# A change to a kernel

A Trainium2 kernel in raw Bass. Each change is traced through the code before it is run; then its result is given, and at the end why.

## The inputs

From the reference program:

~~~python
D_MODEL = 1024
BATCH = 1
SEQ = 256
DEPTH = 2
HEAD_DIM = 64
BLOCK_Q = 128
ROPE_THETA = 10000.0
RMS_EPS = 1e-6
NEG_INF = -1e30
D_FF = 2816
NSA_HEADS = 8
NSA_KV_HEADS = 2
CMP_BLOCK = 32
CMP_STRIDE = 16
CMP_HIDDEN = 256
SLC_BLOCK = 64
N_SELECT = 16
NSA_WINDOW = 512
FORCE_SCORE = 1e9
SWA_HEADS = 8
SWA_KV_HEADS = 2
SWA_WINDOW = 128
FOX_HEADS = 8
MLA_HEADS = 8
MLA_Q_RANK = 256
MLA_KV_RANK = 128
MLA_NOPE_DIM = 64
MLA_ROPE_DIM = 32
MLA_V_DIM = 64
NSA_Q_COLS = NSA_HEADS * HEAD_DIM
NSA_KV_COLS = NSA_KV_HEADS * HEAD_DIM
NSA_GATE_COLS = 3 * NSA_HEADS
SWA_Q_COLS = SWA_HEADS * HEAD_DIM
SWA_KV_COLS = SWA_KV_HEADS * HEAD_DIM
EVEN_SPLITS = (NSA_Q_COLS,) + (NSA_KV_COLS,) * 6 + (NSA_GATE_COLS, SWA_Q_COLS, SWA_KV_COLS, SWA_KV_COLS)
EVEN_IN_COLS = sum(EVEN_SPLITS)
EVEN_OUT_COLS = NSA_Q_COLS + SWA_Q_COLS
FOX_COLS = FOX_HEADS * HEAD_DIM
ODD_SPLITS = (FOX_COLS, FOX_COLS, FOX_COLS, FOX_HEADS, MLA_Q_RANK, MLA_KV_RANK, MLA_ROPE_DIM)
~~~

The reference program's inputs, by name, type and shape:

~~~text
x: float32 [1, 256, 1024]
l0_ffn1_norm: float32 [1024]
l0_ffn1_w_gate: float32 [1024, 2816]
l0_ffn1_w_up: float32 [1024, 2816]
l0_ffn1_w_down: float32 [2816, 1024]
l0_mix_norm: float32 [1024]
l0_w_in: float32 [1024, 2072]
l0_nsa_gate_b: float32 [24]
l0_nsa_q_norm: float32 [64]
l0_nsa_kc_norm: float32 [64]
l0_nsa_ks_norm: float32 [64]
l0_nsa_kw_norm: float32 [64]
l0_cmp_pos_k: float32 [32, 64]
l0_cmp_pos_v: float32 [32, 64]
l0_cmpk_w1: float32 [2048, 256]
l0_cmpk_w2: float32 [256, 64]
l0_cmpv_w1: float32 [2048, 256]
l0_cmpv_w2: float32 [256, 64]
l0_swa_q_norm: float32 [64]
l0_swa_k_norm: float32 [64]
l0_swa_sinks: float32 [8]
l0_w_out: float32 [1024, 1024]
l0_ffn2_norm: float32 [1024]
l0_ffn2_w_gate: float32 [1024, 2816]
l0_ffn2_w_up: float32 [1024, 2816]
l0_ffn2_w_down: float32 [2816, 1024]
l1_ffn1_norm: float32 [1024]
l1_ffn1_w_gate: float32 [1024, 2816]
l1_ffn1_w_up: float32 [1024, 2816]
l1_ffn1_w_down: float32 [2816, 1024]
l1_mix_norm: float32 [1024]
l1_w_in: float32 [1024, 1960]
l1_fox_f_bias: float32 [8]
l1_fox_q_norm: float32 [64]
l1_fox_k_norm: float32 [64]
l1_mla_q_a_norm: float32 [256]
l1_mla_w_q_b: float32 [256, 768]
l1_mla_kv_a_norm: float32 [128]
l1_mla_w_kv_b: float32 [128, 1024]
l1_mla_q_norm: float32 [96]
l1_mla_k_norm: float32 [96]
l1_w_out: float32 [1024, 1024]
l1_ffn2_norm: float32 [1024]
l1_ffn2_w_gate: float32 [1024, 2816]
l1_ffn2_w_up: float32 [1024, 2816]
l1_ffn2_w_down: float32 [2816, 1024]
~~~

## The kernel

This version passes the check below. Parts that the changes do not touch are left out, as marked.

~~~python
from contextlib import ExitStack
import numpy as np
import concourse.bass as bass
from concourse import mybir
F32 = mybir.dt.float32
F32R = mybir.dt.float32r
BF16 = mybir.dt.bfloat16
ALU = mybir.AluOpType
ACT = mybir.ActivationFunctionType
AX = mybir.AxisListType
P = 128
SEQ = 256
NT = SEQ // P
D = 1024
DC = D // P
# ... lines 16 to 18 left out
HD = 64
# ... lines 20 to 24 left out
UNIT = 2048
RAW, SPLIT = 3, 6
LEAD = 4
FFN_UNITS = 3 * NSTEP
# ... lines 29 to 35 left out
M1_OUT = len(M1_PROJ) + 2
M1_UNITS = M1_OUT + 4
# ... lines 38 to 42 left out
U_M1 = 3 * FFN_UNITS + M0_UNITS
U_END = 4 * FFN_UNITS + M0_UNITS + M1_UNITS
NORM_FFN = [0, 2, 3, 5]
NORM_M0, NORM_M1 = 1, 4
# ... lines 47 to 49 left out
T_ID, T_TRI, T_CAUSAL, T_BAND = 0, 128, 384, 512
# ... lines 51 to 69 left out
SLC, WIN, SWA, FOX, MLA = range(5)
ATT = [(SLC, 0), (SLC, 1), (WIN, 0), (WIN, 1), (SWA, 0), (SWA, 1), (MLA, 0), (MLA, 1), (FOX, 0), (FOX, 1)]
M0_POOL, M1_POOL = 3, 3
POOL_UNITS = [*range(U_M0 + M0_OUT, U_M0 + M0_OUT + M0_POOL), *range(U_M1 + M1_OUT, U_M1 + M1_OUT + M1_POOL)]
FOX_T_BANK = (6, 7, 1, 3)
JOBS = 3
QK_RING, T_RING, PT_RING = 4, 2, 5
OUT_OF = {2: 0, 3: 1, 4: 2, 5: 3, 6: 4, 7: 5, 8: 6, 9: 7}
M0_CHAINS = [(1, 0, 4, 0, None), (2, 1, 4, 0, None), (8, 1, 2, 1, 0), (9, 2, 2, 2, 1), (10, 3, 4, 3, None), (11, 0, 4, 3, None), (12, 1, 2, 4, 2)]
M0_TJOBS = [(0, "rot"), (0, "gain"), (1, "rot"), (1, "gain"), (2, "rot"), (3, "rot"), (4, "rot"), (5, "rot"), (6, "rot")]
M1_CHAINS = [("cq", 0, 1), ("ckv", 0, 1), ("q", 0, 2), ("mq", 0, 3), ("mq", 1, 3), ("q", 1, 4), ("mk", 0, 5), ("k", 0, 6), ("mk", 1, 5), ("k", 1, 7)]
def trunk(nc, A, out):
    ctx = ExitStack()
    with ctx:
        def sem(name):
            return ctx.enter_context(nc.semaphore(name))
# ... lines 86 to 89 left out
        def at(name, shape, dt=F32, offset=None):
            size = int(np.prod(shape[1:])) * (2 if dt == BF16 else 4)
            here = place[0] if offset is None else offset
            if offset is None:
                place[0] = here + (size + 31) // 32 * 32
                assert place[0] <= top, (name, place[0] - top)
            return nc.alloc_sbuf_tensor_at(name, shape, dt, offset=here)
        raw = [at(f"raw{i}", [P, UNIT]) for i in range(RAW)]
        w_at = place[0]
# ... lines 99 to 102 left out
        h_at = place[0]
        h_hi = at("h_hi", [P, DC, SEQ], F32R)
        h_lo = at("h_lo", [P, DC, SEQ], F32R)
        a_at = place[0]
# ... lines 107 to 121 left out
        ident = tab[:, T_ID:T_ID + P]
# ... lines 123 to 129 left out
        prob = [at(f"prob{i}", [P, 512]) for i in range(QK_RING)]
        pT = [at(f"pT{i}", [P, 512]) for i in range(PT_RING)]
        nmax = at("nmax", [P, QK_RING, 4])
        nmax2 = at("nmax2", [P, QK_RING, 4])
        den = at("den", [P, QK_RING, 4])
        den2 = at("den2", [P, QK_RING, 4])
        rden = at("rden", [P, QK_RING, 4])
        gden = at("gden", [P, QK_RING, 4])
        esink = at("esink", [P, QK_RING, 4])
        zsink = at("zsink", [P, QK_RING, 4])
# ... lines 140 to 166 left out
        sq1 = at("sq1", [P, NT, 4 * 96])
        natm = [at(f"natm{i}", [P, NT, 4 * 96]) for i in range(2)]
        r2 = at("r2", [P, NT, 4 * 32])
        assert place[0] <= m_at
        place[0] = m_at
# ... lines 172 to 183 stand in the diff
        kmT = at("kmT", [96, 8, SEQ])
        vf = at("vf", [P, NT, 512])
        negDT = at("negDT", [8, SEQ])
        dnat = at("dnat", [P, NT, 8])
        f_raw = at("f_raw", [P, NT, 8])
        fz = at("fz", [P, 16])
        fa = at("fa", [P, 16])
        fe = at("fe", [P, 16])
        fl = at("fl", [P, 16])
        lf = at("lf", [P, NT, 8])
        vm = at("vm", [P, NT, 8, HD])
# ... lines 195 to 201 stand in the diff
        oA_lo = at("oA_lo", [P, 4, SEQ], F32R, offset=a_at + 4 * SEQ * 4)
        mtab = [at(f"mtab{i}", [P, NT, P], offset=a_at + (4 * i + 3) * SEQ * 4) for i in range(2)]
        a_hi_flat = a_hi[:, :, :, :].rearrange("p a b c -> p (a b c)")
        a_lo_flat = a_lo[:, :, :, :].rearrange("p a b c -> p (a b c)")
        cq_hi, cq_lo = (v[:, 0:512].rearrange("p (c t) -> p c t", c=2) for v in (a_hi_flat, a_lo_flat))
        ckv_hi, ckv_lo = (v[:, 512:768] for v in (a_hi_flat, a_lo_flat))
        ps = ctx.enter_context(nc.psum_tensor("ps", [P, 8, 512], F32))
# ... lines 209 to 216 left out
        unit_done = sem("unit_done")
# ... lines 218 to 223 left out
        hlo_ready = sem("hlo_ready")
# ... lines 225 to 234 left out
        g_step = sem("g_step")
# ... lines 236 to 239 left out
        hrs_ready = sem("hrs_ready")
# ... lines 241 to 244 left out
        hT_ready = sem("hT_ready")
# ... lines 246 to 258 left out
        lc_shift = sem("lc_shift")
        lc_exp = sem("lc_exp")
        pc_ready = sem("pc_ready")
        pcT_done = sem("pcT_done")
# ... lines 263 to 269 stand in the diff
        esink_ready = sem("esink_ready")
        exp_done = sem("exp_done")
        ps_ready = sem("ps_ready")
        pt_done = sem("pt_done")
# ... lines 274 to 301 left out
        def job_heads(j):
            b = j % JOBS
            return j // JOBS, int(b > 0), slice(0, 4) if b == 0 else slice(b - 1, 4, 2)
        def of_heads(sl, g):
            return slice(4 * g + sl.start, 4 * g + 4, sl.step or 1)
# ... lines 307 to 310 left out
        def wait_unit(engine, u, more=0):
# ... lines 312 to 330 left out
        def _(sp):
# ... lines 332 to 340 left out
            def ffn(f):
                u0 = U_FFN[f]
                def gate_up(us, c0, more=0):
                    for n, w in enumerate((gates[f], ups[f])):
                        load(us + n, slot(us + n, UNIT, STEP), w[:, :, bass.ds(c0, STEP)], more).then_inc(raw_loaded[(us + n) % RAW], 16)
# ... lines 346 to 357 left out
                load(u, slot(u, UNIT, D), downs[f][:, 2 * NSTEP - 2:2 * NSTEP, :]).then_inc(raw_loaded[u % RAW], 16)
            def mixer(u0, w_in, spans, others, w_out, order):
# ... lines 360 to 365 left out
                for n, (src, inner) in enumerate(parts):
# ... lines 367 to 370 left out
            mixer(U_M0, A["l0_w_in"], M0_COLS,
                  [(4 + 2 * m + n, (w1[:, 8 * n:8 * n + 8, :], CMPH)) for m, w1 in enumerate((w1k, w1v)) for n in range(2)],
# ... lines 373 to 375 left out
            mixer(U_M1, A["l1_w_in"], M1_COLS,
# ... lines 377 to 380 left out
            for i, (t, c0, c1) in enumerate(X_PARTS):
# ... lines 382 to 385 left out
        def _(pool):
# ... lines 387 to 403 left out
            def split(u):
                s = u % RAW
                pool.wait_ge(raw_loaded[s], 16 * (u // RAW) + 16)
                pool.wait_ge(unit_done, u - (SPLIT - 1))
                link(nc.gpsimd.tensor_copy(w_hi[u % SPLIT][:, :], raw[s][:, :]))
                nc.gpsimd.tensor_tensor(w_lo[u % SPLIT][:, :], raw[s][:, :], w_hi[u % SPLIT][:, :].bitcast(F32), ALU.subtract)\
                    .then_inc(pool_split, 1)
# ... lines 411 to 417 stand in the diff
                    w = h * HD
                    src = nat[n % 2][:, :, 0:w]
                    pool.wait_ge(nat_ready, n + 1)
                    if n:
# ... lines 422 to 424 left out
                    inverse_rms(srs[:, n % 4, :], ssq2[:, n % 4, :], ssq[:, n % 4, :], HD, NT * h, hrs_ready)
                    pool.wait_ge(hn_ready, n + 1)
                    for half in range(2):
                        a, b = (32 * half, 32 - 32 * half)
                        z = heads4(nat[n % 2][:, :, :], h, HD)[:, :, :, b:b + 32]
                        sine = rope_q[rope][:, :, None, HD + a:HD + a + 32].to_broadcast([P, NT, h, 32])
# ... lines 431 to 437 left out
            def mixer1():
                c0 = len(M0_CHAINS)
                m = 0
                for n, (what, part, _) in enumerate(M1_CHAINS):
                    width, cnt = {"cq": (256, 2), "ckv": (P, 2), "q": (HD, 8), "k": (HD, 8), "mq": (96, 8), "mk": (96, 8)}[what]
                    pool.wait_ge(hss_done, c0 + n + 1)
                    inverse_rms(srs[:, n % 4, :], ssq2[:, n % 4, :], ssq[:, n % 4, :], width, cnt, hrs_ready)
                    if what in ("mq", "mk"):
# ... lines 446 to 450 left out
                        for half in range(2):
                            a, b = (16 * half, 16 - 16 * half)
                            sine = mtab[int(what == "mk")][:, :, None, 96 + a:112 + a].to_broadcast([P, NT, 4, 16])
# ... lines 454 to 459 left out
            mixer0()
            for n in range(M0_OUT, M0_OUT + M0_POOL):
                split(U_M0 + n)
            norm(2)
# ... lines 464 to 469 stand in the diff
        @block.scalar
        def _(act):
            def split(u, size=UNIT, i=0):
                s = u % RAW
                act.wait_ge(raw_loaded[s], 32 * i + (16 * ((u - s) // RAW) + 16))
                if u >= SPLIT:
                    act.wait_ge(unit_done, 6 * i + (u - (SPLIT - 1)))
                nc.scalar.activation(w_hi[u % SPLIT][:, 0:size], raw[s][:, 0:size], ACT.Copy).then_inc(hi_ready, 1)
            def copy_half(u):
                act.wait_ge(raw_loaded[u % RAW], 16 * (u // RAW) + 16)
                act.wait_ge(unit_done, u - (SPLIT - 1))
                nc.scalar.activation(w_half0[u % SPLIT][:, :], raw[u % RAW][:, 0:UNIT // 2], ACT.Copy).then_inc(hi_ready, 1)
            def split_list(u0, sizes, n):
                if n < len(sizes):
                    split(u0 + n, sizes[n])
                elif u0 + n < U_END:
# ... lines 486 to 491 left out
            def norm(m):
                for i, (t, c0, c1) in enumerate(X_PARTS):
# ... lines 494 to 502 left out
                for c in range(DC):
# ... lines 504 to 506 left out
                    nc.scalar.activation(h_hi[:, c, :], src, ACT.Copy, scale=gain_col(m, c)).then_inc(hhi_ready, 1)
            def ffn(f, last):
                u0 = U_FFN[f]
                def step(j, js):
                    def next_split(n):
                        us = u0 + 3 * js + 4 + n
                        if not isinstance(j, int):
                            split(us, i=j)
                        elif us < U_END:
# ... lines 516 to 518 left out
                    bank = 4 + 2 * (js % 2)
# ... lines 520 to 523 left out
                    act.wait_ge(unit_done, up)
                    nc.scalar.activation(sg[:, :].rearrange("p (b n) -> p b n", b=2), ps[:, bank:bank + 2, 0:SEQ],
                                         ACT.Silu).then_inc(silu_done, 1)
                    act.wait_ge(mul_done, done)
                    nc.scalar.activation(a_hi[:, js % 2, :, :].rearrange("p b n -> p (b n)"), act_v[:, :],
                                         ACT.Copy).then_inc(ahi_ready, 1)
# ... lines 530 to 532 left out
                with act.Fori(0, n_loop) as i:
                    for half in range(2):
                        step(i, 1 + half)
# ... lines 536 to 538 left out
            def att_exp(j):
                a, qt, hs = job_heads(j)
                kind, g = ATT[a]
                s = j % QK_RING
                act.wait_ge(nmax_ready, j + 1)
                if j >= QK_RING:
                    act.wait_ge(pt_done, j - QK_RING + 1)
                n, keys = (4, P) if qt == 0 else (2, SEQ)
                if kind == SWA:
                    nc.scalar.activation(esink[:, s, 0:n], zsink[:, s, 0:n], ACT.Exp).then_inc(esink_ready, 1)
                for i in range(n):
                    ins = nc.scalar.activation(prob[s][:, i * keys:(i + 1) * keys], ps[:, 2 + s, i * keys:(i + 1) * keys], ACT.Exp,
                                               bias=nmax[:, s, i:i + 1], accum_out=den[:, s, i:i + 1])
                ins.then_inc(exp_done, 1)
            def att_evac(j):
# ... lines 554 to 556 left out
                nc.scalar.activation(pT[j % PT_RING][:, :], ps[:, 6 + j % T_RING, :], ACT.Copy).then_inc(pT_ready, 1)
            def att_out(j):
                e = ends_output(j)
                if e is not None:
                    act.wait_ge(pv_done, j + 1)
                    nc.scalar.activation(o_parts(e)[0].rearrange("p c t -> p (c t)"), ps[:, e % 2, :], ACT.Copy).then_inc(ohi_ready, 1)
            def attention(a0, a1):
                j0, j1 = JOBS * a0, JOBS * a1
                for j in range(j0, j0 + 3):
                    att_exp(j)
                for j in range(j0, j1):
                    att_evac(j)
                    if j > j0:
                        att_out(j - 1)
# ... lines 571 to 585 stand in the diff
                    src = ps[:, bank, :].rearrange("p (t n) -> p t n", t=NT)
                    if n >= 2:
                        act.wait_ge(rot_ready, n - 1)
                    ins = nc.scalar.activation(nat[n % 2][:, :, 0:h * HD], src[:, :, 0:h * HD], ACT.Copy)
                    if value is not None:
                        ins = nc.scalar.activation(vN[value][:, :, :], src[:, :, P:2 * P], ACT.Copy)
# ... lines 592 to 602 left out
                act.wait_ge(unit_done, u0 + 4)
                nc.scalar.activation(gateT[:, :], ps[0:24, 0, 0:SEQ], ACT.Copy).then_inc(gateT_ready, 1)
# ... lines 605 to 614 left out
                act.wait_ge(unit_done, u0 + 8)
# ... lines 616 to 619 left out
                nc.scalar.activation(kcv[:, :], ps[0:NCMP, 4, 0:256], ACT.Copy).then_inc(kcv_ready, 1)
# ... lines 621 to 623 left out
                nc.scalar.activation(kcT[:, :, 0:NCMP], ps[:, 7, 0:32].rearrange("p (g c) -> p g c", g=2)[:, :, 0:NCMP],
                                     ACT.Copy).then_inc(kcT_ready, 1)
# ... lines 626 to 644 left out
            def mixer1():
# ... lines 646 to 649 left out
                def rows_out(n):
                    what, part, u = M1_CHAINS[n]
                    act.wait_ge(unit_done, u0 + u + 1)
# ... lines 653 to 678 left out
                    dst = nat1[{"cq": 3, "ckv": 2, "q": part, "k": 2 + part}[what]]
# ... lines 680 to 684 left out
                    nc.scalar.activation(dst[:, :, 0:w], src[:, :, at_:at_ + w], ACT.Copy).then_inc(bank_free, 1)
                    act.wait_ge(bank_free, free[0])
                    act.wait_ge(hss_done, c0 + n)
                    nc.scalar.activation(sq1[:, :, 0:w], dst[:, :, 0:w], ACT.Square).then_inc(hsq_done, 1)
                def values_out(u):
                    act.wait_ge(unit_done, u0 + u + 1)
# ... lines 691 to 693 left out
                def c_hi(n):
                    act.wait_ge(cT_done, n + 1)
                    if n == 0:
                        c = COLS["l1_mla_q_a_norm"][0]
                        for k in range(2):
                            ins = nc.scalar.activation(cq_hi[:, k, :], ps[:, 2, k * SEQ:(k + 1) * SEQ], ACT.Copy, scale=cols[:, c + k:c + k + 1])
                    else:
                        c = COLS["l1_mla_kv_a_norm"][0]
                        ins = nc.scalar.activation(ckv_hi, ps[:, 3, 0:SEQ], ACT.Copy, scale=cols[:, c:c + 1])
                    ins.then_inc(chi_ready, 1)
                def m_evac(n):
                    act.wait_ge(mT_done, n + 1)
                    dst = (qmT if n < 2 else kmT)[:, 4 * (n % 2):4 * (n % 2) + 4, :]
                    nc.scalar.activation(dst.rearrange("p (b h) t -> p b (h t)", b=2), ps[0:96, 2:4, :], ACT.Copy).then_inc(mT_ready, 1)
# ... lines 708 to 710 left out
                act.wait_ge(unit_done, u0 + 1)
                src = ps[:, 0, :].rearrange("p (t n) -> p t n", t=NT)
                nc.scalar.activation(nat1[3][:, :, 0:248], src[:, :, 8:256], ACT.Copy)
                nc.scalar.activation(f_raw[:, :, :], src[:, :, 0:8], ACT.Copy)
# ... lines 715 to 735 left out
                rows_out(8)
                rows_out(9)
                m_evac(2)
                values_out(8)
                m_evac(3)
# ... lines 741 to 748 stand in the diff
            act.dma_start(ident, A["shape_tables"][:, T_ID:T_ID + P]).then_inc(ident_loaded, 16)
            act.dma_start(par[:, :], A["columns"]).then_inc(par_loaded, 16)
            norm(0)
            act.dma_start(rows[:, :], A["rows"].partition_broadcast(P)).then_inc(rows_loaded, 16)
            act.dma_start(tab[:, P:T_COLS], A["shape_tables"][:, P:T_COLS]).then_inc(rows_loaded, 16)
# ... lines 754 to 756 left out
            nc.scalar.activation(id_b[:, :], ident, ACT.Copy)
            nc.scalar.activation(mask0[:, :], tab[:, T_CAUSAL:T_CAUSAL + P], ACT.Copy)
            nc.scalar.activation(mask1[:, P:2 * P], tab[:, T_CAUSAL:T_CAUSAL + P], ACT.Copy)
            nc.scalar.activation(mask1w[:, P:2 * P], tab[:, T_CAUSAL:T_CAUSAL + P], ACT.Copy)
            nc.scalar.activation(mask1w[:, 0:P], tab[:, T_BAND:T_BAND + P], ACT.Copy).then_inc(cast_ready, 1)
# ... lines 762 to 773 left out
        def _(dve):
# ... lines 775 to 779 left out
            def split(us, size=UNIT, more=0):
                dve.wait_ge(hi_ready, more + (before(us) + 1))
                nc.vector.tensor_tensor(w_lo[us % SPLIT][:, 0:size], raw[us % RAW][:, 0:size],
                                        w_hi[us % SPLIT][:, 0:size].bitcast(F32), ALU.subtract).then_inc(lo_ready, 1)
            def copy_half(u):
                dve.wait_ge(hi_ready, before(u) + 1)
                nc.vector.tensor_copy(w_half1[u % SPLIT][:, :], raw[u % RAW][:, UNIT // 2:UNIT]).then_inc(lo_ready, 1)
            def split_list(u0, sizes, n):
                if n < len(sizes):
                    split(u0 + n, sizes[n])
                elif u0 + n < U_END:
# ... lines 791 to 794 left out
            def norm(m):
                for c in range(DC):
                    dve.wait_ge(hhi_ready, DC * m + 2 * (c // 2) + 2)
                    src = ps[:, T_BANK[m] + c // 2, (c % 2) * SEQ:(c % 2 + 1) * SEQ]
                    nc.vector.scalar_tensor_tensor(out=h_lo[:, c, :], in0=src, scalar=gain_col(m, c), in1=h_hi[:, c, :].bitcast(F32),
                                                   op0=ALU.mult, op1=ALU.subtract).then_inc(hlo_ready, 1)
            def add_to_x(m, bank, scale, last_unit):
                for i, (t, c0, c1) in enumerate(X_PARTS):
                    if i < N_PARTS - 1:
                        dve.wait_ge(acc_ready, (N_PARTS - 1) * m + i + 1)
                    else:
                        dve.wait_ge(unit_done, last_unit + 1)
# ... lines 807 to 811 left out
            def ffn(f, last):
                u0 = U_FFN[f]
                def step(j, js):
# ... lines 815 to 823 left out
                    bank = 4 + 2 * (js % 2)
# ... lines 825 to 830 left out
                    nc.vector.tensor_tensor(act_v[:, :].rearrange("p (b n) -> p b n", b=2), sg[:, :].rearrange("p (b n) -> p b n", b=2),
                                            ps[:, bank:bank + 2, SEQ:2 * SEQ], ALU.mult).then_inc(mul_done, 1)
# ... lines 833 to 845 left out
            def att_max(j):
                a, qt, hs = job_heads(j)
                kind, g = ATT[a]
                s = j % QK_RING
                n = 4 if qt == 0 else 2
                dve.wait_ge(qk_done, j + 1)
                if j >= QK_RING:
                    dve.wait_ge(exp_done, j - QK_RING + 1)
# ... lines 854 to 867 left out
            def att_scale(j):
                a, qt, hs = job_heads(j)
                kind, g = ATT[a]
# ... lines 871 to 885 left out
                nc.vector.tensor_tensor(pr, pr, r[:, s, 0:n, None].to_broadcast([P, n, 512 // n]), ALU.mult).then_inc(ps_ready, 1)
# ... lines 887 to 893 left out
            def attention(a0, a1):
                j0, j1 = JOBS * a0, JOBS * a1
# ... lines 896 to 904 left out
            def mixer0():
# ... lines 906 to 917 left out
                def build_flat():
                    dve.wait_ge(unit_done, u0 + 1)
# ... lines 920 to 930 left out
                def chain(n):
                    u, bank, h, rope, value = M0_CHAINS[n]
# ... lines 933 to 936 left out
                    dve.wait_ge(hrs_ready, n + 1)
# ... lines 938 to 943 left out
                    dst = heads4(t1[n % 2][:, :, :], h, HD)
# ... lines 945 to 959 left out
                def compressed_keys():
# ... lines 961 to 966 left out
                    nc.vector.tensor_tensor(kcd[:, :].rearrange("p (g two d) -> p g two d", g=2, two=2),
                                            kn[:, :, None, :].to_broadcast([NCMP, 2, 2, HD]),
                                            rows[0:NCMP, None, None, c:c + HD].to_broadcast([NCMP, 2, 2, HD]), ALU.mult).then_inc(kcn_ready, 1)
# ... lines 970 to 973 left out
                def compressed_shift():
# ... lines 975 to 979 left out
                    nc.vector.tensor_tensor(lc3, lc3, lc_n[:, :, None].to_broadcast([P, 16, NCMP]), ALU.add).then_inc(lc_shift, 1)
                def compressed_probabilities():
# ... lines 982 to 988 left out
                    nc.vector.tensor_tensor(lc3, lc3, lc_r[:, :, None].to_broadcast([P, 16, NCMP]), ALU.mult).then_inc(pc_ready, 1)
# ... lines 990 to 1025 left out
            def mixer1():
# ... lines 1027 to 1040 left out
                def sums(n):
                    what, part, _ = M1_CHAINS[n]
                    dve.wait_ge(hsq_done, c0 + n + 1)
                    if what in ("cq", "ckv"):
                        w = 256 if what == "cq" else P
                        dst, src = ssq[:, n % 4, 0:NT], sq1[:, :, 0:w]
                    else:
                        w = 96 if what in ("mq", "mk") else HD
                        dst, src = ssq[:, n % 4, :].rearrange("p (t h) -> p t h", t=NT), heads4(sq1[:, :, 0:4 * w], 4, w)
                    nc.vector.tensor_reduce(dst, src, AX.X, ALU.add).then_inc(hss_done, 1)
                def scaled(n):
                    what, part, _ = M1_CHAINS[n]
                    dve.wait_ge(hrs_ready, c0 + n + 1)
                    if what in ("cq", "ckv"):
                        w = 256 if what == "cq" else P
                        z = chain_rows(n)[:, :, 0:w]
                        nc.vector.tensor_tensor(z, z, srs[:, n % 4, 0:NT, None].to_broadcast([P, NT, w]), ALU.mult).then_inc(rot_ready, 1)
# ... lines 1058 to 1067 left out
                    nc.vector.tensor_tensor(z, z, g[:, None, None, :].to_broadcast([P, NT, 4, HD]), ALU.mult).then_inc(rot_ready, 1)
# ... lines 1069 to 1155 left out
        def _(pe):
# ... lines 1157 to 1181 left out
            def down(us, lhs, bank, start=False):
                down_tile(us, lhs, bank, 0, start)
                down_tile(us, lhs, bank, 1, start).then_inc(unit_done, 1)
            def down_last(us, lhs_a, lhs_b, bank, before_b):
# ... lines 1186 to 1190 left out
                down_tile(us, lhs_a, bank, 1).then_inc(unit_done, 1)
                down_tile(us + 1, lhs_b, bank, 1, stop=True).then_inc(unit_done, 1)
            def ffn(f):
                u0 = U_FFN[f]
                m = NORM_FFN[f]
                def gate_up(j, js):
                    bank = 4 + 2 * (js % 2)
                    u = u0 + (3 * js - 1 if js else 0)
                    loop = not isinstance(j, int)
                    if loop:
                        pe.wait_ge(mul_done, 2 * j + (NSTEP * f + js - 1))
                    elif js > 1:
                        pe.wait_ge(mul_done, NSTEP * f + js - 1)
                    for n in range(2):
                        us = u + n
                        wait_unit(pe, us, 6 * j if loop else 0)
                        w = wslot(us, UNIT, STEP)
                        for b in range(2):
                            for k in range(DC):
                                if js == 0 and n == 0:
                                    pe.wait_ge(hlo_ready, DC * m + max(k + 1, 2 * b + 2))
                                ins = passes(ps[:, bank + b, n * SEQ:(n + 1) * SEQ], tuple(v[:, k, b * P:(b + 1) * P] for v in w),
                                             (h_hi[:, k, :], h_lo[:, k, :]), k == 0, k == DC - 1)
                        ins.then_inc(unit_done, 1)
                def activations(js):
                    return a_hi[:, js % 2, :, :], a_lo[:, js % 2, :, :]
                def down_step(j, js):
                    us = u0 + down_index(js)
                    loop = not isinstance(j, int)
# ... lines 1220 to 1223 left out
                for b in range(4):
                    nc.tensor.matmul(ps[:, b, :], zero_b[:, :], zero_b[:, 0:1].to_broadcast([P, 512]), start=True, stop=False)
# ... lines 1226 to 1229 left out
                with pe.Fori(int(f == 0), (NSTEP - 3) // 2) as i:
                    for half in range(2):
                        gate_up(i, 1 + half)
                        down_step(i, half)
# ... lines 1234 to 1238 left out
                          lambda: pe.wait_ge(alo_ready, NSTEP * (f + 1)))
            def att_qk(j):
                a, qt, hs = job_heads(j)
                kind, g = ATT[a]
                if j >= QK_RING:
# ... lines 1244 to 1277 stand in the diff
                    pe.wait_ge(pT_ready, j - T_RING + 1)
                for c in range(4):
                    ins = nc.tensor.transpose(ps[:, 6 + j % T_RING, c * P:(c + 1) * P], prob[j % QK_RING][:, c * P:(c + 1) * P], ident)
                ins.then_inc(pt_done, 1)
            def att_pv(j):
                a, qt, hs = job_heads(j)
                kind, g = ATT[a]
# ... lines 1285 to 1287 left out
                bank = ps[:, g, :].rearrange("p (c t) -> p c t", c=2)
                pt = pT[j % PT_RING][:, :].rearrange("p (h q) -> p h q", h=4) if qt == 0 else \
                    pT[j % PT_RING][:, :].rearrange("p (h k q) -> p k h q", h=2, k=2)
                fresh = kind in (SWA, FOX, MLA)
                if kind in (SLC, WIN, SWA):
                    v = vN[{SLC: 0, WIN: 1, SWA: 2}[kind]]
                    if qt == 0:
                        for par in range(2):
                            r = slice(par * HD, (par + 1) * HD)
                            ins = nc.tensor.matmul(bank[r, :, 0:P], v[:, 0, g * HD:(g + 1) * HD], pt[:, par:4:2, :], start=fresh, stop=fresh)
                    else:
                        r = slice(hs.start * HD, (hs.start + 1) * HD)
                        for kc in range(2):
                            ins = nc.tensor.matmul(bank[r, :, P:SEQ], v[:, kc, g * HD:(g + 1) * HD], pt[:, kc, :, :], start=fresh and kc == 0,
                                                   stop=kind != SLC and kc == 1)
                else:
                    for n, i in enumerate(range(4)[hs]):
                        h = 4 * g + i
                        r = slice((h % 2) * HD, (h % 2 + 1) * HD)
                        for kc in range(qt + 1):
                            v = vf[:, kc, h * HD:(h + 1) * HD] if kind == FOX else vm[:, kc, h, :]
                            ins = nc.tensor.matmul(bank[r, i // 2, qt * P:(qt + 1) * P], v, pt[:, n, :] if qt == 0 else pt[:, kc, n, :],
                                                   start=kc == 0, stop=kc == qt)
                ins.then_inc(pv_done, 1)
            def attention(a0, a1, before_loop=None):
# ... lines 1313 to 1327 stand in the diff
            def project(u0, n, width, bank, between=None):
                us = u0 + n
                wait_unit(pe, us)
                w = wslot(us, DC * width, width)
                for t in range(NT):
                    if t and between:
                        between()
                    for k in range(DC):
                        if us == U_M1 and t == 0:
                            pe.wait_ge(hlo_ready, DC * NORM_M1 + k + 1)
                        ins = passes(ps[:, bank, t * 256:t * 256 + width], tuple(v[:, k, t * P:(t + 1) * P] for v in (h_hi, h_lo)),
                                     tuple(v[:, k, :] for v in w), k == 0, k == DC - 1)
                ins.then_inc(unit_done, 1)
# ... lines 1341 to 1348 left out
            def mixer0():
                u0 = U_M0
                def tjob(j):
                    n, what = M0_TJOBS[j]
                    pe.wait_ge(rot_ready, n + 1)
                    if j >= 2:
                        pe.wait_ge(hT_ready, j - 1)
                    src = t1[n % 2] if what == "rot" and M0_CHAINS[n][2] == 4 else qg
                    for c in range(2):
                        for t in range(NT):
                            ins = nc.tensor.transpose(ps[:, 5 + j % 2, c * SEQ + t * P:c * SEQ + (t + 1) * P],
                                                      src[:, t, c * P:(c + 1) * P], ident)
                    ins.then_inc(hT_done, 1)
                def proj(u):
# ... lines 1363 to 1370 left out
                    bank = [c[1] for c in M0_CHAINS if c[0] == u][0]
                    project(u0, u, M0_COLS[M0_PROJ.index(u)][1], bank)
                def hidden(u):
# ... lines 1374 to 1381 left out
                    ins.then_inc(unit_done, 1)
# ... lines 1383 to 1385 left out
                for m in range(2):
                    for k in range(DC):
                        pe.wait_ge(hlo_ready, DC * NORM_M0 + max(k + 1, 2))
                        ins = passes(ps[:, 4, m * SEQ:(m + 1) * SEQ], tuple(v[:, k, m * P:(m + 1) * P] for v in w),
                                     (h_hi[:, k, :], h_lo[:, k, :]), k == 0, k == DC - 1)
                ins.then_inc(unit_done, 1)
# ... lines 1392 to 1398 left out
                ins.then_inc(unit_done, 1)
# ... lines 1400 to 1412 left out
                for m in range(2):
                    for g in range(2):
                        for half in range(2):
                            ins = nc.tensor.matmul(ps[0:NCMP, 4, m * P + g * HD:m * P + (g + 1) * HD], hid[:, m, half, g * NCMP:(g + 1) * NCMP],
                                                   w2[:, m, half, :], start=half == 0, stop=half == 1)
# ... lines 1418 to 1420 left out
                for g in range(2):
                    ins = nc.tensor.transpose(ps[:, 7, g * 16:g * 16 + NCMP], kcd[:, g * P:(g + 1) * P], ident[0:NCMP, 0:NCMP])
# ... lines 1423 to 1425 left out
                pe.wait_ge(hT_ready, 4)
                for t in range(NT):
                    for h in range(8):
                        r = slice((h % 2) * HD, (h % 2 + 1) * HD)
                        c = (t * 4 + h // 2) * 16
                        ins = nc.tensor.matmul(ps[:, (4, 7)[h % 2], c:c + NCMP], qaT[r, h // 2, t * P:(t + 1) * P],
# ... lines 1432 to 1441 left out
                for b in range(4):
                    if b >= 2:
                        pe.wait_ge(pcT_ready, b - 1)
                    for h in (2 * b, 2 * b + 1):
                        for t in range(NT):
                            ins = nc.tensor.transpose(ps[0:NCMP, (4, 7)[b % 2], (h % 2) * SEQ + t * P:(h % 2) * SEQ + (t + 1) * P],
                                                      lc[:, t, h, 0:NCMP], ident)
                    ins.then_inc(pcT_done, 1)
                def compressed_values():
                    tjob(8)
                    pe.wait_ge(nat_ready, len(M0_CHAINS))
                    pe.wait_ge(pcT_ready, 4)
                    for g in range(2):
                        for par in range(2):
                            nc.tensor.matmul(ps[par * HD:(par + 1) * HD, g, :].rearrange("p (c t) -> p c t", c=2), kcv[:, P + g * HD:P + (g + 1) * HD],
# ... lines 1457 to 1462 stand in the diff
                u0 = U_M1
                c0 = len(M0_CHAINS)
                o0 = len(M0_TJOBS)
                def proj(u, between=None):
# ... lines 1467 to 1469 left out
                    elif i >= 2:
                        pe.wait_ge(bank_free, i - 2)
                    project(u0, u, M1_COLS[i][1], i % 2, between)
                def c_T(n):
                    pe.wait_ge(rot_ready, c0 + n + 1)
                    for c in range(2 - n):
                        for t in range(NT):
                            ins = nc.tensor.transpose(ps[:, 2 + n, c * SEQ + t * P:c * SEQ + (t + 1) * P], nat1[3 - n][:, t, c * P:(c + 1) * P], ident)
                    ins.then_inc(cT_done, 1)
                def m_T(n):
# ... lines 1480 to 1482 left out
                    for h in range(4):
                        for t in range(NT):
                            ins = nc.tensor.transpose(ps[0:96, 2 + h // 2, (h % 2) * SEQ + t * P:(h % 2) * SEQ + (t + 1) * P],
                                                      natm[n % 2][:, t, h * 96:(h + 1) * 96], ident)
# ... lines 1487 to 1495 left out
                for half in range(2):
                    for t in range(NT):
                        for c in range(2):
                            ins = passes(ps[:, 4 + 2 * half + t, 0:384], tuple(v[:, c, t * P:(t + 1) * P] for v in (cq_hi, cq_lo)),
                                         tuple(v[:, c, half * 384:(half + 1) * 384] for v in w), c == 0, c == 1)
                ins.then_inc(unit_done, 1)
# ... lines 1502 to 1506 left out
                for half in range(2):
                    for t in range(NT):
                        ins = passes(ps[:, 4 + 2 * half + t, :], (ckv_hi[:, t * P:(t + 1) * P], ckv_lo[:, t * P:(t + 1) * P]),
                                     tuple(v[:, 0, half * 512:(half + 1) * 512] for v in w), True, True)
                ins.then_inc(unit_done, 1)
# ... lines 1512 to 1515 left out
                for j in range(4):
# ... lines 1517 to 1521 left out
                    for c in range(2):
                        for t in range(NT):
                            ins = nc.tensor.transpose(ps[:, FOX_T_BANK[j], c * SEQ + t * P:c * SEQ + (t + 1) * P],
                                                      nat1[j][:, t, c * P:(c + 1) * P], ident)
# ... lines 1526 to 1530 left out
                nc.tensor.matmul(ps[0:8, 0, P:SEQ], lf[:, 1, :], tri, start=False, stop=True)
                nc.tensor.matmul(ps[:, 0, SEQ:SEQ + 8], tri, lf[:, 0, :], start=True, stop=True)
                nc.tensor.matmul(ps[:, 0, SEQ + 8:SEQ + 16], ones, lf[:, 0, :], start=True, stop=False)
                nc.tensor.matmul(ps[:, 0, SEQ + 8:SEQ + 16], tri, lf[:, 1, :], start=False, stop=True).then_inc(dt_done, 1)
# ... lines 1535 to 1540 stand in the diff
            pe.wait_ge(ident_loaded, 16)
            pe.wait_ge(const_ready, 1)
            norm(0)
            ffn(0)
            norm(1)
# ... lines 1546 to 1569 left out
        seen = (np.arange(NCMP) * CS + CB - 1)[None, :] <= pos
# ... lines 1571 to 1590 left out
~~~

## The check

Each version is built for the chip and then run in the instruction-level simulator with its race detector on. The run must end, and the outputs must be finite and agree with the reference within bounds. A version can fail by a data race, a semaphore race, a deadlock, NaN or inf, wrong values, a read of memory that it has not written, or a refusal by the build. The simulator fills memory that was never written with NaN and refuses most reads of bytes that still belong to an earlier tile. The race detector takes semaphore waits and drains, with what follows from them, as order. Queue order serves between TensorE's matmuls and transposes, except in the row-tile case below; on another engine it does not order a compute instruction's write after an earlier compute instruction's read, whatever the distance. It also counts as data races, when nothing orders them, two engines on one PSUM bank and 32-partition quadrant, reads included; two matmuls from different row tiles of one tiling mode into one bank and quadrant; and two Pool instructions in which different Q7 cores both read or both write the same 16 partitions, the cores being counted from each operand's start partition. A wait on an engine's compute instruction covers its earlier compute instructions. Most reads of SBUF or PSUM bytes last written under another tensor's name are refused, padding included.

## Change 1, to the kernel above

~~~diff
--- before.py
+++ after.py
@@ -172,12 +172,13 @@
         qaT = at("qaT", [P, 4, SEQ])
         qrT = at("qrT", [P, 4, SEQ])
         qbT = at("qbT", [P, 4, SEQ])
-        kT = [at(f"kT{i}", [P, 2, SEQ]) for i in range(3)]
+        k_even = [at(f"k_even{i}", [P, 2, SEQ]) for i in range(3)]
+        k_odd = [at(f"k_odd{i}", [P, 2, SEQ], offset=a_at + 8 * SEQ * i) for i in range(3)]
         vN = [at(f"vN{i}", [P, NT, 2 * HD]) for i in range(3)]
         rope_q = [at(f"rope_g{i}", [P, NT, P]) for i in range(5)]
         nsink = at("nsink", [P, 8])
         gate = at("gate", [P, NT * 24])
-        gateT = at("gateT", [24, SEQ], offset=a_at)
+        gateT = at("gateT", [24, SEQ], offset=a_at + 24 * SEQ)
         pcT = at("pcT", [NCMP, 8, SEQ], offset=h_at)
         place[0] = m_at
         qmT = at("qmT", [96, 8, SEQ])
@@ -195,7 +196,8 @@
         kr = at("kr", [P, NT, 32])
         fgain = at("fgain", [P, HD])
         qfT = at("qfT", [P, 4, SEQ], offset=h_at)
-        kfT = at("kfT", [P, 4, SEQ], offset=h_at + 4 * SEQ * 4)
+        kf_even = at("kf_even", [P, 4, SEQ], offset=h_at + 4 * SEQ * 4)
+        kf_odd = at("kf_odd", [P, 4, SEQ], offset=w_at + (U_M1 + M1_UNITS) % SPLIT * UNIT * 4)
         oB_hi = at("oB_hi", [P, 4, SEQ], F32R, offset=h_at + 8 * SEQ * 4)
         oB_lo = at("oB_lo", [P, 4, SEQ], F32R, offset=h_at + 12 * SEQ * 4)
         oA_hi = at("oA_hi", [P, 4, SEQ], F32R, offset=a_at)
@@ -263,7 +265,7 @@
         pcT_ready = sem("pcT_ready")
         glog_ready = sem("glog_ready")
         gexp_ready = sem("gexp_ready")
-        even_done = sem("even_done")
+        zeros_ready = sem("zeros_ready")
         qk_done = sem("qk_done")
         nmax_ready = sem("nmax_ready")
         zsink_ready = sem("zsink_ready")
@@ -411,7 +413,16 @@
             def inverse_rms(dst, tmp, src, width, n, signal, parts=P):
                 link(nc.gpsimd.tensor_scalar(tmp[0:parts, 0:n], src[0:parts, 0:n], 1.0 / width, EPS, ALU.mult, ALU.add))
                 nc.gpsimd.tensor_tensor(dst[0:parts, 0:n], tmp[0:parts, 0:n], mhalf[0:parts, 0:n], ALU.pow).then_inc(signal, 1)
+            zeroed = [0]
+            def key_zeros(even, odd):
+                for half in (even, odd):
+                    zeroed[0] += 1
+                    nc.gpsimd.memset(half, 0.0).then_inc(zeros_ready, 1)
+                    pool.wait_ge(zeros_ready, zeroed[0])
             def mixer0():
+                pool.wait_ge(hlo_ready, DC * (NORM_M0 + 1))
+                for i in range(3):
+                    key_zeros(k_even[i][HD:P, :, :], k_odd[i][0:HD, :, :])
                 for n, (u, bank, h, rope, value) in enumerate(M0_CHAINS):
                     if n == 2:
                         compressed_keys()
@@ -464,6 +475,9 @@
             norm(3)
             norm(4)
             mixer1()
+            pool.wait_ge(unit_done, U_M1 + M1_OUT)
+            pool.wait_ge(hrs_ready, len(M0_CHAINS) + len(M1_CHAINS))
+            key_zeros(kf_even[HD:P, :, :], kf_odd[0:HD, :, :])
             for n in range(M1_OUT, M1_OUT + M1_POOL):
                 split(U_M1 + n)
             norm(5)
@@ -571,15 +585,21 @@
                     if j + 3 < j1:
                         att_exp(j + 3)
                 att_out(j1 - 1)
+            def copy_keys(bank, even, odd):
+                nc.scalar.activation(even[0:HD].rearrange("p c t -> p (c t)"), ps[0:HD, bank, :], ACT.Copy)
+                nc.scalar.activation(odd[HD:P].rearrange("p c t -> p (c t)"), ps[HD:P, bank, :], ACT.Copy).then_inc(hT_ready, 1)
             def copy_T(job_bank, dst):
                 nc.scalar.activation(dst, ps[:, job_bank, :], ACT.Copy).then_inc(hT_ready, 1)
             def mixer0():
                 u0 = U_M0
-                job_dst = [qrT[:, 0:2, :], qaT[:, 0:2, :], qrT[:, 2:4, :], qaT[:, 2:4, :], kT[0][:, :, :], kT[1][:, :, :],
-                           qbT[:, 0:2, :], qbT[:, 2:4, :], kT[2][:, :, :]]
+                job_dst = [qrT[:, 0:2, :], qaT[:, 0:2, :], qrT[:, 2:4, :], qaT[:, 2:4, :], 0, 1,
+                           qbT[:, 0:2, :], qbT[:, 2:4, :], 2]
                 def t_evac(j):
                     act.wait_ge(hT_done, j + 1)
-                    copy_T(5 + j % 2, job_dst[j].rearrange("p c t -> p (c t)"))
+                    if isinstance(job_dst[j], int):
+                        copy_keys(5 + j % 2, k_even[job_dst[j]][:, :, :], k_odd[job_dst[j]][:, :, :])
+                    else:
+                        copy_T(5 + j % 2, job_dst[j].rearrange("p c t -> p (c t)"))
                 def rows_out(n):
                     u, bank, h, rope, value = M0_CHAINS[n]
                     act.wait_ge(unit_done, u0 + u + 1)
@@ -741,8 +761,11 @@
                 values_out(9)
                 for j in range(4):
                     act.wait_ge(hT_done, o0 + j + 1)
-                    dst = (qfT[:, 0:2, :], qfT[:, 2:4, :], kfT[:, 0:2, :], kfT[:, 2:4, :])[j]
-                    copy_T(FOX_T_BANK[j], dst.rearrange("p c t -> p (c t)"))
+                    c = slice(2 * (j % 2), 2 * (j % 2) + 2)
+                    if j < 2:
+                        copy_T(FOX_T_BANK[j], qfT[:, c, :].rearrange("p c t -> p (c t)"))
+                    else:
+                        copy_keys(FOX_T_BANK[j], kf_even[:, c, :], kf_odd[:, c, :])
                 attention(A_M1, A_END)
                 for n in range(M1_OUT + M1_POOL, M1_UNITS + LEAD):
                     w_split(n)
@@ -1244,34 +1267,22 @@
                     pe.wait_ge(exp_done, j - QK_RING + 1)
                 mk = mask0 if qt == 0 else mask1w if kind == SWA else mask1
                 n = 4 if qt == 0 else 2
+                keys = P * (qt + 1)
                 nc.tensor.matmul(ps[:, 2 + j % QK_RING, :], id_b[:, :], mk[:, None, :].to_broadcast([P, n, 512 // n]), start=True, stop=False)
-                heads = range(0, 4, 2) if qt == 0 else range(hs.start, 4, 2)
-                for n, i in enumerate(heads):
-                    ins = att_head(j, i, n if qt else 2 * n, qt == 1 and n == 1)
-                ins.then_inc(qk_done if qt else even_done, 1)
-            def att_qk_odd(j):
-                a, qt, hs = job_heads(j)
-                if qt == 0:
-                    pe.wait_ge(even_done, a + 1)
-                    att_head(j, 1, 1, False)
-                    att_head(j, 3, 3, True).then_inc(qk_done, 1)
-            def att_head(j, i, n, end):
-                a, qt, hs = job_heads(j)
-                kind, g = ATT[a]
-                h = 4 * g + i
-                keys = P * (qt + 1)
-                dst = ps[:, 2 + j % QK_RING, n * keys:(n + 1) * keys]
-                r = slice((h % 2) * HD, (h % 2 + 1) * HD)
-                if kind == MLA:
-                    q, k = qmT[:, h, qt * P:(qt + 1) * P], kmT[:, h, 0:keys]
-                elif kind == FOX:
-                    q, k = qfT[r, h // 2, qt * P:(qt + 1) * P], kfT[r, h // 2, 0:keys]
-                else:
-                    q = (qbT if kind == SWA else qrT)[r, h // 2, qt * P:(qt + 1) * P]
-                    k = kT[{SLC: 0, WIN: 1, SWA: 2}[kind]][r, g, 0:keys]
-                if kind == FOX:
-                    nc.tensor.matmul(dst, ident[0:8, h:h + 1].to_broadcast([8, P]), negDT[:, 0:keys], start=False, stop=False)
-                return nc.tensor.matmul(dst, q, k, start=False, stop=end)
+                for n, i in enumerate(range(4)[hs]):
+                    h = 4 * g + i
+                    dst = ps[:, 2 + j % QK_RING, n * keys:(n + 1) * keys]
+                    if kind == MLA:
+                        q, k = qmT[:, h, qt * P:(qt + 1) * P], kmT[:, h, 0:keys]
+                    elif kind == FOX:
+                        q, k = qfT[:, h // 2, qt * P:(qt + 1) * P], (kf_even, kf_odd)[h % 2][:, h // 2, 0:keys]
+                    else:
+                        q = (qbT if kind == SWA else qrT)[:, h // 2, qt * P:(qt + 1) * P]
+                        k = (k_even, k_odd)[h % 2][{SLC: 0, WIN: 1, SWA: 2}[kind]][:, g, 0:keys]
+                    if kind == FOX:
+                        nc.tensor.matmul(dst, ident[0:8, h:h + 1].to_broadcast([8, P]), negDT[:, 0:keys], start=False, stop=False)
+                    ins = nc.tensor.matmul(dst, q, k, start=False, stop=i == range(4)[hs][-1])
+                ins.then_inc(qk_done, 1)
             def att_pT(j):
                 pe.wait_ge(ps_ready, j + 1)
                 if j >= T_RING:
@@ -1313,15 +1324,12 @@
                 j0, j1 = JOBS * a0, JOBS * a1
                 for j in range(j0, j0 + 3):
                     att_qk(j)
-                    att_qk_odd(j)
                 if before_loop:
                     before_loop()
                 for j in range(j0, j1):
                     if j + 3 < j1:
                         att_qk(j + 3)
                     att_pT(j)
-                    if j + 3 < j1:
-                        att_qk_odd(j + 3)
                     if j > j0:
                         att_pv(j - 1)
                 att_pv(j1 - 1)
@@ -1457,6 +1465,7 @@
                                              pcT[:, 4 * g + par:4 * g + 4:2, :], start=True, stop=False)
                     pe.wait_ge(hT_ready, len(M0_TJOBS))
                 compressed_values()
+                pe.wait_ge(zeros_ready, 6)
                 attention(A_M0, A_M1)
                 out_proj(u0, M0_OUT, 0, lambda e: (h_hi[:, 2 * e:2 * e + 2, :], h_lo[:, 2 * e:2 * e + 2, :]))
             def mixer1():
@@ -1535,6 +1544,7 @@
                 def banks_free():
                     pe.wait_ge(hT_ready, o0 + 4)
                     pe.wait_ge(dt_ready, 1)
+                    pe.wait_ge(zeros_ready, 8)
                 pe.wait_ge(mT_ready, 4)
                 attention(A_M1, A_END, banks_free)
                 out_proj(u0, M1_OUT, 4, lambda e: tuple(v[:, 2 * (e % 2):2 * (e % 2) + 2, :] for v in ((oA_hi, oA_lo) if e < 2 else (oB_hi, oB_lo))))
~~~

### Trace

1. The diff, hunk by hunk.
   - Allocation, mixer 0: `kT` becomes `k_even` (m region, same size) plus `k_odd` (a region, `a_at + 2048*i`). `gateT` moves to `a_at + 6144`.
   - Allocation, mixer 1: `kfT` becomes `kf_even` (same bytes) plus `kf_odd` in a weight slot.
   - Semaphores: `even_done` goes, `zeros_ready` comes.
   - Pool: `key_zeros`, called three times in `mixer0` and once after `mixer1`.
   - ACT: `copy_keys`; job lists for T jobs 4, 5, 8 and FOX jobs 2, 3.
   - PE: `att_qk` takes all heads, over 128 rows except MLA's 96; `att_qk_odd` and `att_head` go.
   - PE: waits `zeros_ready` 6 and 8.

2. Bytes in the a region. `k_odd[i]` is 2*256*4 = 2048 bytes, at 0, 2048 and 4096, ending at 6144. `gateT` is 1024 bytes, 6144 to 7168. `oA_lo` sits at 4096 with 4096 bytes, so the region reaches 8192. There is no overlap between the new tensors. `mtab` at 3072 and 7168 belongs to mixer 1, with `ffn(1)` and `ffn(2)` rewriting `a_hi` between. Hidden allocations could name this region too; the printed ones do not collide.

3. Is the a region free when Pool zeroes `k_odd[i][0:HD]`? `ffn(0)` read `a_hi` and `a_lo` on PE. Pool waits `hlo_ready` for 8*(1+1) = 16, the last `h_lo` chunk of norm 1. That chunk comes from PE transposes of x, which include `add_to_x`, whose last part waits `unit_done, last_unit + 1`. PE completes matmuls in order, so its FFN reads are over. ACT writes `k_odd` partitions 64 to 127 only after `hT_done`, later still. Closed.

4. Pool cores. Memset of partitions 64 to 127 counts cores from its start partition, so cores 0 to 3 write what cores 4 to 7 normally serve. The Trainium skill says consecutive Pool instructions are no barrier between cores. `key_zeros` increments `zeros_ready` and waits for `zeroed[0]` after every memset: 1, 2, then 3, 4, then 5, 6. Neighbours inside are ordered. After the sixth, the chain loop begins with everything complete. Before the first, `hlo_ready` 16 depends on Pool's part of norm 1, as far as the printed lines show.

5. The mixer 1 call. Its neighbours before are chain 9, `("k", 1, 7)`, which ends in `inverse_rms`, and the rotations of chain 8, earlier. `hrs_ready` must reach 7 + 10 = 17, which is chain 9's own increment, and a wait on it covers Pool's earlier work. The counter reaches 7 and 8 in `zeroed`, after which `split` starts. `zeros_ready` has one incrementing engine and grows only by waited steps, so no semaphore race arises.

6. `kf_odd` is 4096 bytes at slot s = (U_M1 + M1_UNITS) % 6 of the weights, slot pitch 8192. The layout line of `w_hi` is left out; with the hi slots contiguous from `w_at` this is `w_hi[s]`. Previous owner: unit U_M1+M1_UNITS-6 = U_M1+M1_OUT-2. Pool waits `unit_done, U_M1 + M1_OUT`, so units through M1_OUT-1 are done. Pool's units M1_OUT to M1_OUT+2 use s+2, s+3, s+4; M1_OUT+3 uses s+5. None hits s.

7. Could the next owner overwrite `kf_odd` during attention? That is unit U_M1+M1_UNITS, n = M1_UNITS. ACT splits it in `for n in range(M1_OUT + M1_POOL, M1_UNITS + LEAD)`, placed after `attention(A_M1, A_END)`. The last `att_out(j1 - 1)` waits `pv_done` for the final job, which follows every QK read on PE. The slot's own `unit_done` wait would not protect it, but this program position does. Closed.

8. `kf_even` lies at h_at+4096 to h_at+8192, inside `h_hi`. Its zero half is written at `unit_done` U_M1+M1_OUT, after all projections that read `h_hi`. The live half is written by ACT after FOX transposes, which PE issues after those units. The two halves touch different partitions. `qfT` ends at h_at+4096, and `oB_hi` starts at h_at+8192.

9. Does the Pool wait close a cycle? PE reaches unit M1_OUT-1 needing chains that Pool served in `mixer1()`, already past. PE's `zeros_ready` 8 is after those units. Out-projection units need Pool's splits, issued after the memsets and waiting for nothing newer. Raw slots of units M1_OUT to M1_OUT+2 simply stay full longer. In mixer 0, Pool's wait on `hlo_ready` needs only norm 1. No cycle.

10. Readers against writers. Mixer 0: PE waits `hT_ready` for 9 and `zeros_ready` 6 before `attention(A_M0, A_M1)`. `copy_keys` does two ACT copies and one increment on the second, so the job count stays one each; the increment covers the first copy. Mixer 1: `banks_free` waits `hT_ready` o0+4 and `zeros_ready` 8. It runs after the first three `att_qk`, jobs 18, 19, 20, all (MLA, 0), which use `qmT` and `kmT`. FOX begins at job 24, inside the loop. Closed.

11. Values. Each key tile of kinds SLC, WIN, SWA was read at `[r, g]`, both halves populated. `k_even` keeps partitions 0 to 63 and `k_odd` 64 to 127, the rest zero, so K=128 gives the same sum over the wanted half; the other half adds finite q times 0. For FOX, chunk `h // 2` and parity `h % 2` select the same rows. `c` is 0:2 for j=2 and 2:4 for j=3, as before. All 128 partitions of `qrT`, `qbT`, `qfT` are written by `copy_T`.

12. Loop of `att_qk` by hand. Job 0: hs = 0:4, keys 128, dst columns 0, 128, 256, 384, stop at i=3. Job 1: i = 0, 2, keys 256, columns 0 and 256, stop at i=2. Job 2: i = 1, 3, stop at 3. Job 29: i = 1, 3 of group 1, same pattern. `n` is reused only after the mask matmul. The mask matmul with start covers all 512 columns, and each head accumulates. `qk_done` rises once per job, as `att_max` expects.

13. Row tiles. The removed `even_done` wait separated row tiles 0 and 64 in one bank. Heads now use 128 rows (MLA 96 from row 0), so these two tiles no longer meet. FOX's 8-row `negDT` matmul starts at row 0 and is followed by a 128-row one. The check names tiles of one mode; these are different modes with the same origin row. The mask matmul of 128 rows before it stands in the same relation. No conflict shows.

14. Banks and timing. Moving the odd heads ahead of `att_pT(j)` keeps bank 2 + j%4, guarded by `exp_done, j - QK_RING + 1` at the start of `att_qk`. In mixer 1, jobs 18, 19, 20 use banks 4, 5, 2; bank 3, last of `FOX_T_BANK`, is first used by job 21, after `banks_free`. Memset and copy operands start at partition 0 or 64, in SBUF for Pool and PSUM to SBUF for ACT, which is legal.

15. Weighing. No certain fault was found. The riskiest new access is `kf_odd` in a weight slot: the `unit_done, U_M1 + M1_OUT` wait closes its start, and ACT's split after attention closes its end. What remains is a hidden alias in the a region or the slot layout, or an earlier Pool instruction before the first memset. The forecast is a pass.

Verdict before the run: it passes the check (chance of passing: 82 in 100).

### Result

The version passed the check.

## Why change 1 passed

A near version failed with a data race:

~~~text
RaceCondition: Serialization hazard (Pool instruction with Q7 core 4 writing SBUF partitions 64-79 then Pool instruction with Q7 core 0 writing SBUF partitions 64-79): the earlier instruction is Pool instruction #109 and engine Pool is only synchronized with Pool instructions through #108 when the current instruction issues; two Q7 cores both reading, or both writing, the same 16 SBUF partitions at the same time can corrupt data and hang the Pool engine (seen on trn2 hardware). Make the Pool engine wait for the earlier instruction's completion before it issues the current one.
Earlier instruction:
[cut]
~~~

From that version to this one:

~~~diff
--- before.py
+++ after.py
@@ -477,4 +477,5 @@
             mixer1()
             pool.wait_ge(unit_done, U_M1 + M1_OUT)
+            pool.wait_ge(hrs_ready, len(M0_CHAINS) + len(M1_CHAINS))
             key_zeros(kf_even[HD:P, :, :], kf_odd[0:HD, :, :])
             for n in range(M1_OUT, M1_OUT + M1_POOL):
~~~

The easiest place to break is the first memset of the second `key_zeros` call. `kf_even[HD:P, :, :]` starts at partition 64, so Q7 core 0 writes partitions 64-79. In the preceding full-partition Pool work, core 4 writes them. The message gives the rule: Pool must wait for the earlier instruction's completion, because its queue does not hold one core back for another. The Trainium skill's GPSIMD reference likewise says consecutive Pool instructions are no barrier between cores.

The last Pool work of `mixer1()` is the final chain's `inverse_rms`, whose closing `ALU.pow` increments `hrs_ready`. With 7 entries in `M0_CHAINS` and 10 in `M1_CHAINS`, `pool.wait_ge(hrs_ready, len(M0_CHAINS) + len(M1_CHAINS))` waits for 17, that instruction's own increment.

The near version lacks only this line. Its message pairs core 4 with core 0 on partitions 64-79, with Pool synchronized through #108 but not #109. Instruction #109 is likely that pow and the later one likely the first memset, since the message prints neither. The run also shows that `pool.wait_ge(unit_done, U_M1 + M1_OUT)` does not imply completion of #109.

Inside `key_zeros`, `pool.wait_ge(zeros_ready, zeroed[0])` follows every memset, which separates the two halves and whatever comes next. The mixer 0 call passed behind its `hlo_ready` wait of 16.

On a chip. No chip run of this version is shown, and a pass in the simulator leaves that open.

The trace in hindsight. The forecast was right. Step 5 decided it: it recounted 7 + 10 = 17 and tied that value to the last chain's own increment, while step 4 had set out the shifted core map. 

Step 15 ranked the `kf_odd` slot as the riskiest access, whereas the near run places the demonstrated fault at the Pool core handover, which the trace had closed earlier. Step 4 on norm 1 and step 6 on the place of `w_hi` rested on left-out lines, as did part of step 3. The pass settles, for the simulator, the hidden aliases in the a region, the slot layout and the Pool instruction before the first memset.

To carry over. When a Pool instruction on operands starting at partition 64 follows Pool work starting at partition 0, check that a wait or an explicit drain on Pool covers the completion of the very last earlier instruction, for example by counting that instruction's own increment; a wait on another engine's progress may not cover it.
